# A change to a kernel

A Trainium2 kernel in Tile. Each change is traced through the code before it is run; then its result is given, and at the end why.

## The inputs

From the reference program:

~~~python
D_MODEL = 1024
BATCH = 1
SEQ = 256
DEPTH = 2
CHUNK = 64
N_META = 16
N_EVEN = (DEPTH + 1) // 2
N_ODD = DEPTH // 2
EPS = 1e-6
D_FF = 4 * D_MODEL
HG_HEADS = 4
HG_K = 128
HG_V = (D_MODEL // 2) // HG_HEADS
HG_KW = HG_HEADS * HG_K
HG_VW = HG_HEADS * HG_V
MLA_HEADS = 4
NOPE = 128
ROPE = 64
V_DIM = (D_MODEL // 2) // MLA_HEADS
QK_DIM = NOPE + ROPE
Q_RANK = 256
KV_RANK = 256
ROPE_THETA = 10000.0
Q_BLOCK = 128
IN_SPLITS = (HG_KW, 2 * HG_KW, 2 * HG_KW + HG_VW, 2 * HG_KW + 2 * HG_VW,
             2 * HG_KW + 2 * HG_VW + Q_RANK, 2 * HG_KW + 2 * HG_VW + Q_RANK + KV_RANK)
IN_COLS = 2 * HG_KW + 2 * HG_VW + Q_RANK + KV_RANK + ROPE
POOL_WINDOWS = (2, 4, 8, 16)
POOL_GROUPS = len(POOL_WINDOWS)
POOL_G = D_MODEL // POOL_GROUPS
N_A_LAYERS = DEPTH // 2
N_B_LAYERS = DEPTH - N_A_LAYERS
CONV_WIDTH = 3
N_HEADS = 8
HEAD_DIM = D_MODEL // (2 * N_HEADS)
V_HEAD_DIM = 2 * HEAD_DIM
QK_WIDTH = N_HEADS * 2 * HEAD_DIM
V_WIDTH = N_HEADS * V_HEAD_DIM
PLE_DIM = 256
def setup_inputs(seed=0):
    out = dict(first_inputs(seed))
    for name, value in second_inputs(seed + 1).items():
        if name != "x":
            out[name + "_2"] = value
    return out
def setup_inputs(seed=0):
    import zlib
    import numpy as np
    out = dict(_drawn_inputs(seed))
    spreads = {}
    factors = {'mlp_norm': 8.31,
     'hgrn_out_norm': 33.159,
     'mla_q_a_norm': 8.0,
     'mla_kv_a_norm': 8.0,
     'q_norm': 8.0,
     'k_norm': 8.0,
     'g_pre_ple_2': 41.216,
     'g_subln_2': 171.904,
     'pool_scale': 18.729,
     'g_pre_mix_2': 6.242,
     'g_post_mix_2': 36.174,
     'g_pre_ffn_2': 17.832,
     'g_post_ffn_2': 38.2,
     'g_post_ple_2': 38.679,
     'g_kv_2': 8.0,
     'rel_bias_2': 7.839,
     'diff_lambda_2': 4.13}
    for name, (base, spread) in spreads.items():
        noise = np.random.default_rng([zlib.crc32(name.encode()), seed]).standard_normal(out[name].shape)
        drawn = base * np.exp(spread * noise) if base else spread * noise
        out[name] = __import__('jax').numpy.asarray(drawn.astype(out[name].dtype))
    for name, factor in factors.items():
        out[name] = (out[name] * factor).astype(out[name].dtype)
    return out
~~~

## The kernel

This version passes the check below. Parts that the changes do not touch are left out, as marked.

~~~python
from contextlib import ExitStack
import math
import numpy as np
import concourse.bass as bass
import concourse.tile as tile
from concourse import mybir
from concourse._compat import with_exitstack
F32 = mybir.dt.float32
F32R = mybir.dt.float32r
I32 = mybir.dt.int32
AF = mybir.ActivationFunctionType
ALU = mybir.AluOpType
AX = mybir.AxisListType
PSUM = mybir.MemoryType.PSUM if hasattr(mybir, "MemoryType") else bass.MemoryType.PSUM
P = 128
D = 1024
KB = D // P
NM = 16
L = 272
FF = 4096
FF2 = 2816
NF2 = FF2 // P
EPS = 1e-6
NEG = -1.0e30
LAMBDA_INIT = 0.8 - 0.6 * math.exp(-0.3 * 1)
HP = 600
FFN_ORDER = [4, 0, 5, 1, 6, 2, 7, 3] + list(range(8, NF2))
SC_ORDER = (3, 0, 4, 1, 2, 5, 6, 7)
SC_FIRST = ((0, 1), (0, 2), (0, 0), (1, 1), (1, 2), (1, 0), (2, 1), (2, 2))
LEVELS = (32, 16, 8, 4, 2, 1)
def _blk(w, k, m):
    return w[k * P:(k + 1) * P, m * P:(m + 1) * P]
def _swap(w):
    half = w.shape[-1] // 2
    return np.concatenate([w[..., half:], w[..., :half]], axis=-1)
def _in_tile(w, t):
    if t == "kr":
        kr = w[:, 2560:2624]
        cols = np.concatenate([_swap(kr), kr], axis=1)
    else:
        c0 = {"q": 0, "f": 512, "v": 1024, "g": 1536, "cq": 2048, "ckv": 2304}[t[:-1]] + P * int(t[-1])
        cols = w[:, c0:c0 + P]
    return np.concatenate([_blk(cols, k, 0) for k in range(KB)], axis=1)
def _up(w, m):
    return np.concatenate([_blk(w, k, m) for k in range(KB)], axis=1)
def _q_up(w, pair):
    out = []
    for h in (2 * pair, 2 * pair + 1):
        c = w[:, 192 * h:192 * h + 192]
        rope = c[:, P:192]
        r2 = np.concatenate([_swap(rope), rope], axis=1)
        out += [_blk(c, 0, 0), _blk(c, 1, 0), _blk(r2, 0, 0), _blk(r2, 1, 0)]
    return np.concatenate(out, axis=1)
def _kv_k(w):
    return np.concatenate([_blk(w, k, 2 * h) for h in range(4) for k in range(2)], axis=1)
def _kv_v(w):
    v = np.concatenate([w[:, 256 * h + P:256 * h + 256] for h in range(4)], axis=1)
    return np.concatenate([v[:P], v[P:]], axis=1)
def _rows(w, k):
    return w[k * P:(k + 1) * P]
ORDER = ("L16 cq ckv kr Q0 L32 L8 K0 K1 RK Q1 KR L2 L1 v2 kd RQ v0 vv v3 v1 L4 S0 eb vt S2 st H1 S1 g2 g1 H0 g0 g3").split()
ON_POOL = (5, 7, 9, 11, 12, 13, 16, 23, 25, 28, 29, 30, 31, 32)
SEG_IN = {"cq": ["cq0", "cq1"], "ckv": ["ckv0", "ckv1"], "kr": ["kr"], **{f"{a}{j}": [f"{a}{j}"] for j in range(4) for a in "vg"}}
def weight_plan():
    plan = []
    def add(key, fn):
        plan.append((key, fn))
    def ins(ts):
        for t in ts:
            add(("in", t), lambda a, t=t: _in_tile(a["w_in"][0], t))
# ... lines 71 to 93 left out
    def proj(i):
        for k in range(2):
            add(("proj", i, k), lambda a, i=i, k=k: _rows(a["w_ple_proj_2"][i], k))
# ... lines 97 to 102 left out
    def ffn(i):
        for k in range(KB):
            add(("ffu", i, k), lambda a, k=k: np.concatenate(
                [_rows(a["w_ffn_up_2"][i], k)[:, 0:512], _rows(a["w_ffn_up_2"][i], k)[:, FF2:FF2 + 512]], axis=1))
        for f in range(4, NF2):
            add(("gate", i, f), lambda a, f=f: _up(a["w_ffn_up_2"][i], f))
            add(("upp", i, f), lambda a, f=f: _up(a["w_ffn_up_2"][i], NF2 + f))
        for k in range(NF2):
            add(("ffd", i, k), lambda a, k=k: _rows(a["w_ffn_down_2"][i], k))
        for k in range(KB):
            add(("pleg", i, k), lambda a, k=k: _rows(a["w_ple_gate_2"][i], k))
# ... lines 114 to 130 left out
    ffn(1)
    return plan
def _fm(v):
    v = np.asarray(v)
    return v.reshape(-1, P).T
COLS = {}
def pack_cols(a):
    out, off = [], 0
    def add(name, m):
        nonlocal off
        m = np.asarray(m)
        COLS[name] = (off, m.shape[1])
        out.append(m)
        off += m.shape[1]
    def rope(g):
        r = g[P:]
        return np.concatenate([_swap(r), r])[:, None]
    for i in range(2):
        add(f"mix_norm{i}", _fm(a["mix_norm"][i]))
# ... lines 150 to 153 left out
    add("kva", _fm(a["mla_kv_a_norm"][0]))
    add("qn", np.asarray(a["q_norm"][0])[:P, None])
    add("qr", rope(np.asarray(a["q_norm"][0])))
    add("kn", np.asarray(a["k_norm"][0])[:P, None])
    add("kr", rope(np.asarray(a["k_norm"][0])))
    add("pscale", _fm(a["pool_scale"][0]))
# ... lines 160 to 162 left out
            add(f"fc{i}_{t}", _fm(a["w_ffn_conv_2"][i, t]))
    return np.ascontiguousarray(np.concatenate(out, axis=1))
ROWS = ["g_pre_mix_2", "g_post_mix_2", "g_pre_ffn_2", "g_post_ffn_2", "g_pre_ple_2", "g_post_ple_2"]
def pack_rows(a):
    rows = [np.asarray(a[n])[i] for n in ROWS for i in range(2)] + [np.asarray(a["g_kv_2"])]
    return np.ascontiguousarray(np.stack(rows))
def row_of(name, i=0):
    return 12 if name == "g_kv_2" else 2 * ROWS.index(name) + i
def const_tables():
    s = np.arange(P)[:, None]
    t = np.arange(P)[None, :]
    parts, where, off = [], {}, 0
    def add(name, m):
        nonlocal off
        where[name] = (off, m.shape[1])
        parts.append(m.astype(np.float32))
        off += m.shape[1]
    add("eye", s == t)
    add("rope_rows", (s >= 64) & (t >= 0))
    add("fold", s % 64 == t)
    add("mask0", s == t)
    for m in LEVELS:
        add(f"mask{m}", (s // 64 == t // 64) & (s // (2 * m) == t // (2 * m)) & (s % (2 * m) < m) & (t % (2 * m) >= m))
    half = 32
    inv = 10000.0 ** (-np.arange(half, dtype=np.float32) / np.float32(half))
    ang = np.arange(L, dtype=np.float32)[None, :] * inv.astype(np.float32)[:, None]
    cos, sin = np.cos(ang), np.sin(ang)
    add("cs", np.concatenate([-sin, sin, cos, cos], axis=0))
    add("anti", s + t == P - 1)
    return np.ascontiguousarray(np.concatenate(parts, axis=1)), where
def bucket_table():
    dist = np.arange(256)
    ratio = np.maximum(dist, 1).astype(np.float32) / np.float32(16)
    large = 16 + (np.log(ratio).astype(np.float32) / np.float32(math.log(128 / 16)) * np.float32(16)).astype(np.int32)
    large = np.minimum(large, 31)
    bucket = np.where(dist < 16, dist, large)
    hot = np.zeros((33, 384), np.float32)
    for e in range(383):
        d = 255 - e
        hot[bucket[d] if d >= 0 else 32, e] = 1.0
    hot[32, 383] = 1.0
    return hot
CONSTS, CWHERE = const_tables()
NCONST = CONSTS.shape[1] - P
@with_exitstack
def tile_forward(ctx: ExitStack, tc: tile.TileContext, wts, hT_in, pT_in, cols_in, rows_in, gsub_in, lam_in,
                 relb_in, consts_in, hot_in, out, dbg=None, stop=None):
    nc = tc.nc
    V, S, G, T = nc.vector, nc.scalar, nc.gpsimd, nc.tensor
    plan = [k for k, _ in weight_plan()]
    const = ctx.enter_context(tc.tile_pool(name="const", bufs=1, reuse_waits="tile"))
    dram = ctx.enter_context(tc.tile_pool(name="dram", bufs=1, space=bass.MemoryType.DRAM))
    banks = {}
    def psum_pool(stack, name, nmm, nsm, nacc):
        banks["pool"] = stack.enter_context(
            tc.tile_pool(name=name, bufs=1, space=bass.MemoryType.PSUM, reuse_waits="tile"))
        banks["n"] = {"mm": nmm, "sm": nsm, "acc": nacc}
    def ps(name="mm", tag="mm"):
        return banks["pool"].tile([P, 512], F32, tag=tag, name=name, bufs=banks["n"][tag])
    def sm(name="sm"):
        return ps(name, "sm")
    cols = const.tile([P, cols_in.shape[1]], F32, name="cols")
    eye = const.tile([P, P], F32, name="eye")
    eps = const.tile([P, 1], F32, name="eps")
    V.memset(eps, EPS)
    mhalf = const.tile([P, 12], F32, name="mhalf")
    V.memset(mhalf, -0.5)
    def col(name, j=0, n=1):
        o = COLS[name][0] + j
        return cols[:, o:o + n]
    rawp = ctx.enter_context(tc.tile_pool(name="rawp", bufs=4))
    splitA = ctx.enter_context(tc.tile_pool(name="splitA", bufs=5))
    FIRST = 2
    class Stream:
        def __init__(self):
            self.parts, self.raw = {}, {}
            self.done = self.used = self.loaded = 0
            self.wide = None
            self.cap = len(plan)
            self.cuts = {0: (slice(0, 512), slice(512, 1024))}
            self.between = lambda c: None
            self.limit = max(i for i, k in enumerate(plan) if k[0] == "out") + 1 + FIRST
            self.ahead = 4
        def widen(self, pool):
            self.wide, self.first, self.limit, self.ahead = pool, self.limit, len(plan), 6
        def load(self, upto):
            while self.loaded < min(upto, self.limit):
                n = self.loaded
                src = self.raw[n] = rawp.tile([P, 1024], F32, tag="raw", name="raw")
                for c in self.cuts.get(n, (slice(0, 1024),)):
                    nc.sync.dma_start(src[:, c], wts[n][:, c])
                    self.between(c.stop)
                self.loaded += 1
        def emit(self, upto):
            while self.done < min(upto, self.limit, self.cap):
                n = self.done
                self.load(n + 1)
                src = self.raw.pop(n)
                pool = splitA if self.wide is None or (n - self.first) % 8 >= 3 else self.wide
                hi = pool.tile([P, 1024], F32R, tag="hi", name="hi")
                lo = pool.tile([P, 1024], F32R, tag="lo", name="lo")
                for c in self.cuts.get(n, (slice(0, 1024),)):
                    S.activation(hi[:, c], src[:, c], AF.Copy)
                    (G if n in ON_POOL else V).tensor_tensor(lo[:, c], src[:, c], hi[:, c].bitcast(F32), ALU.subtract)
                self.parts[n] = (hi, lo)
                self.done += 1
            if self.cap < len(plan):
                self.load(min(upto, self.done + 4))
        def get(self, *key):
            n = self.used
            assert plan[n] == key, (plan[n], key)
            self.used += 1
            self.emit(n + 1 + self.ahead)
            return self.parts.pop(n)
    ws = Stream()
    def mm3(o, wh, wl, xh, xl, start, stop):
        T.matmul(o, wh, xh, start=start, stop=False)
        T.matmul(o, wh, xl, start=False, stop=False)
        T.matmul(o, wl, xh, start=False, stop=stop)
    def mm3a(o, xh, xl, wh, wl, start, stop):
        T.matmul(o, xh, wh, start=start, stop=False)
        T.matmul(o, xh, wl, start=False, stop=False)
        return T.matmul(o, xl, wh, start=False, stop=stop)
    def split(hi, lo, src, eng=V):
        ins = S.activation(hi, src, AF.Copy)
        return ins, eng.tensor_tensor(lo, src, hi.bitcast(F32), ALU.subtract)
    TG = ((0, NM), (NM, NM + P), (NM + P, L))
    blk1 = ExitStack()
    main1 = blk1.enter_context(tc.tile_pool(name="main1", bufs=1, reuse_waits="tile"))
    h = main1.tile([P, KB, L], F32, name="h")
    uh = main1.tile([P, KB, L], F32R, name="uh")
    ul = main1.tile([P, KB, L], F32R, name="ul")
    R2 = main1.tile([P, L], F32, name="R2")
    mixs = ExitStack()
    ps1 = ExitStack()
    psum_pool(ps1, "ps1", 2, 6, 0)
    nc.sync.dma_start(cols, cols_in)
    nc.sync.dma_start(h[:, 0:2, :], hT_in[:, 0:2, :])
    ws.between = lambda c: c == 512 and nc.sync.dma_start(h[:, 2:4, :], hT_in[:, 2:4, :])
    ws.emit(1)
    ws.between = lambda c: None
    nc.sync.dma_start(h[:, 4:8, :], hT_in[:, 4:8, :])
    ws.emit(4)
    S.preload_act_table_set("natural_log_exp_and_others")
    ctabp = mixs.enter_context(tc.tile_pool(name="ctab", bufs=1, reuse_waits="tile"))
    ctab = ctabp.tile([P, NCONST], F32, name="ctab")
    nc.sync.dma_start(ctab, consts_in[:, 0:NCONST])
    V.tensor_copy(eye, ctab[:, CWHERE["eye"][0]:CWHERE["eye"][0] + P])
    def ct(name):
        o, n = CWHERE[name]
        return ctab[:, o:o + n]
    ones = const.tile([P, P], F32, name="ones")
    V.memset(ones, 1.0)
    zero = const.tile([P, 1], F32, name="zero")
    V.memset(zero, 0.0)
    def rstd_exp(o, src, n):
        S.activation(o, src, AF.Ln, bias=eps, scale=1.0 / n)
        S.activation(o, o, AF.Exp, scale=-0.5)
    mx = mixs.enter_context(tc.tile_pool(name="mx", bufs=1, reuse_waits="tile"))
    def T4(name, dt=F32):
        return mx.tile([P, 4 * L], dt, tag="T4", name=name, bufs=13)
    def row1(name, tag="row", bufs=4):
        return mx.tile([P, L], F32, tag=tag, name=name, bufs=bufs)
    def row(name):
        return rowp.tile([P, L], F32, tag="row", name=name, bufs=4)
    rowp = mx
    def v4(t):
        return t.rearrange("p (h t) -> p h t", h=4)
    def hs(t, j, n=1):
        return t[:, j * L:(j + n) * L]
    def hg_split(m, gname, t0=0):
        S.activation(uh[:, m, t0:], h[:, m, t0:], AF.Copy, scale=col(gname, m))
        V.scalar_tensor_tensor(ul[:, m, t0:], h[:, m, t0:], col(gname, m), uh[:, m, t0:].bitcast(F32), ALU.mult, ALU.subtract)
    smask = T4("smask")
    G.memset(smask, 1.0)
    G.memset(v4(smask)[:, :, 0:1], 0.0)
    G.memset(v4(smask)[:, :, NM:L].rearrange("p h (n g) -> p h n g", g=64)[:, :, :, 0:1], 0.0)
    pss = sm("pss")
    for k in range(KB):
        hg_split(k, "mix_norm0")
    def in_gemm(t):
        wh, wl = ws.get("in", t)
        o = ps("z" + t, "sm" if t[0] == "f" else "mm")
        for k in range(KB):
            mm3(o[:, :L], wh[:, k * P:(k + 1) * P], wl[:, k * P:(k + 1) * P], uh[:, k, :], ul[:, k, :], k == 0, k == KB - 1)
        return o[:, :L]
    zf = [in_gemm(f"f{j}") for j in range(3)]
    sqs = [T4("sq0"), T4("sq0")]
    for i in range(2):
        S.activation(sqs[i], h[:, 4 * i:4 * i + 4, :].rearrange("p k t -> p (k t)"), AF.Square)
    V.tensor_tensor(sqs[0], sqs[0], sqs[1], ALU.add)
    V.tensor_tensor(hs(sqs[0], 0, 2), hs(sqs[0], 0, 2), hs(sqs[0], 2, 2), ALU.add)
    for k in range(2):
        T.matmul(pss[:, :L], ones, hs(sqs[0], k), start=k == 0, stop=k == 1)
    r0 = mx.tile([P, L], F32, name="r0")
    rstd_exp(r0, pss[:, :L], D)
    def in_tile(t, dst):
        V.tensor_tensor(dst, in_gemm(t), r0, ALU.mult)
    lbw = mx.tile([P, 4], F32, name="lbw")
    lbs = mx.tile([P, 4], F32, name="lbs")
    lb = mx.tile([P, 4], F32, name="lb")
    l1m = mx.tile([P, 4], F32, name="l1m")
    V.tensor_tensor(lbw, col("lb", 0, 4), col("lb", 0, 4), ALU.subtract)
    S.activation(lbw, lbw, AF.Exp)
    V.reciprocal(lbs, lbw)
    V.tensor_tensor(lbw, lbw, lbs, ALU.mult)
    V.tensor_tensor(lb, lbw, lbw, ALU.subtract)
    S.activation(l1m, lb, AF.Ln, bias=1.0, scale=-1.0)
    kT, Ab, Eg = T4("kT"), T4("Ab"), T4("Eg")
    b = T4("b")
    for pair in range(2):
        F, A, E, B_ = (hs(t, 2 * pair, 2) for t in (kT, Ab, Eg, b))
        for j in range(2):
            V.tensor_tensor(hs(kT, 2 * pair + j), zf[2 * pair + j] if 2 * pair + j < 3 else in_gemm("f3"), r0, ALU.mult)
        S.activation(A, F, AF.Abs)
        S.activation(A, A, AF.Exp, scale=-1.0)
        S.activation(A, A, AF.Ln, bias=1.0)
        V.scalar_tensor_tensor(A, F, 0.0, A, ALU.min, ALU.subtract)
        V.tensor_scalar(E, F, -1.0, 80.0, ALU.mult, ALU.min)
        S.activation(E, E, AF.Exp)
        for j in range(2 * pair, 2 * pair + 2):
# ... lines 384 to 394 left out
    att = [mx.tile([n, 4, n], F32, name=f"att{i}") for i, n in enumerate((NM, P, P))]
# ... lines 396 to 400 left out
            def right(t):
                return t if m == 0 else t.rearrange("p (b g) -> p b g", g=2 * m)[:, :, m:2 * m]
# ... lines 403 to 414 left out
    def level(m):
        X = T4("X")
        QK = T4("QK")
        if m >= 16:
            def parts(t):
                w = v4(t)[:, :, NM:L].rearrange("p h (n g) -> p h n g", g=2 * m)
                return w[:, :, :, 0:m], w[:, :, :, m:2 * m], w[:, :, :, m - 1:m]
        else:
            def parts(t):
                w = t.rearrange("p (n g) -> p n g", g=2 * m)
                return w[:, :, 0:m], w[:, :, m:2 * m], w[:, :, m - 1:m]
# ... lines 426 to 457 left out
    krs = mx.tile([P, L], F32, name="krs")
    krr = mx.tile([P, L], F32, name="krr")
    def rotary_key():
        in_tile("kr", krz)
        S.activation(krs, krz, AF.Square)
        V.scalar_tensor_tensor(krm, krz, col("kr"), ct("cs"), ALU.mult, ALU.mult)
        pf = sm("pf")
        T.matmul(pf[:, :L], ct("fold"), krm, start=True, stop=True)
        S.activation(krr, pf[:, :L], AF.Copy)
# ... lines 467 to 469 left out
    QN, QR, KN, KR, RK, RQ = [], [], [], [], [], []
    rqk = mx.tile([P, 24], F32, name="rqk")
    def heads_rstd(sq, scale, bias, c0):
        pq = sm("prq")
        for hd in range(4):
            for gi, (a0, a1) in enumerate(TG):
                c = 3 * hd + gi
                T.matmul(pq[:, c:c + 1], sq[:, hd * L + a0:hd * L + a0 + P], ones[:, 0:1], start=True, stop=True)
        r = rqk[:, c0:c0 + 12]
        V.tensor_scalar(r, pq[:, 0:12], scale, bias, ALU.mult, ALU.add)
        G.tensor_tensor(r, r, mhalf, ALU.pow)
        return [r[:, 3 * hd:3 * hd + 3] for hd in range(4)]
# ... lines 482 to 498 left out
    def query_heads(i):
# ... lines 500 to 504 left out
        for hd in (2 * i, 2 * i + 1):
# ... lines 506 to 521 left out
            t = mx.tile([P, L], F32, name=f"QR{hd}")
            S.activation(t, pf[:, :L], AF.Copy)
            QR.append(t)
    def scaled_keys():
        for hd in range(4):
            pr = sm("prk")
            for gi, (a0, a1) in enumerate(TG):
                n = a1 - a0
                T.matmul(pr[:, a0:a1], RK[hd][:, gi:gi + 1].to_broadcast([P, P]), eye[:, 0:n], start=True, stop=True)
            V.tensor_tensor(KN[hd], pr[:, :L], KN[hd], ALU.mult)
            t = mx.tile([P, L], F32, name=f"KR{hd}")
            V.tensor_tensor(t, pr[:, :L], krr, ALU.mult)
            KR.append(t)
    vatt = []
    def values():
        ch, cl = lat["ckv"]
        wvh, wvl = ws.get("kvv", 0)
        for gi, (a0, a1) in enumerate(TG):
            o = sm("pvv")
            for k in range(2):
                mm3a(o, ch[:, k, a0:a0 + P], cl[:, k, a0:a0 + P], wvh[:, k * 512:(k + 1) * 512], wvl[:, k * 512:(k + 1) * 512],
                     k == 0, k == 1)
            t = mx.tile([P, 512], F32, name=f"vatt{gi}")
            S.activation(t, o, AF.Copy)
            vatt.append(t)
    ptm = mx.tile([P, 512], F32, name="ptm")
    G.memset(ptm, 0.0)
    def softmax_group(gi):
# ... lines 550 to 554 left out
        mxv = mx.tile([n, 4], F32, tag="mxv", name="mxv", bufs=2)
        smv = mx.tile([n, 4], F32, tag="smv", name="smv", bufs=2)
# ... lines 557 to 568 left out
        for hd in heads:
            V.tensor_scalar(prv[:, hd, :], prv[:, hd, :], smv[:, hd:hd + 1], None, ALU.mult)
            pt = sm("ptr")
            for ki in range(gi + 1):
# ... lines 573 to 589 left out
    def to_tokens(src, name):
        res = []
        for gi, (a0, a1) in enumerate(TG):
            n = a1 - a0
            pt = sm("pt")
            for j in range(4):
                T.transpose(pt[0:n, j * P:(j + 1) * P], src[:, j * L + a0:j * L + a1], eye)
            d = mx.tile([n, 512], F32, name=f"{name}{gi}")
            S.activation(d, pt[0:n, :], AF.Copy)
            res.append(d)
        return res
    tok = {}
    eb, kd, qe = T4("eb"), T4("kd"), T4("qe")
    elast = mx.tile([P, 4, 4], F32, name="elast")
    def decay():
        S.activation(eb, b, AF.Exp)
        G.tensor_tensor(qe, q, eb, ALU.mult)
        V.tensor_copy(elast.unsqueeze(3), v4(eb)[:, :, NM:L].rearrange("p h (n g) -> p h n g", g=64)[:, :, :, 63:64])
    def decayed_keys():
        bm, br = v4(b)[:, :, 0:NM], v4(b)[:, :, NM:L].rearrange("p h (n g) -> p h n g", g=64)
        V.tensor_tensor(v4(kd)[:, :, 0:NM], bm[:, :, NM - 1:NM].to_broadcast([P, 4, NM]), bm, ALU.subtract)
        V.tensor_tensor(v4(kd)[:, :, NM:L].rearrange("p h (n g) -> p h n g", g=64),
                        br[:, :, :, 63:64].to_broadcast([P, 4, 4, 64]), br, ALU.subtract)
        S.activation(kd, kd, AF.Exp)
        G.tensor_tensor(kd, kd, kT, ALU.mult)
        tok["k"] = to_tokens(kd, "ktok")
    states = [None]
    def state(gi, p0, cn):
        pst = sm("pst")
# ... lines 619 to 622 left out
        ns = mx.tile([P, 512], F32, tag="st", name="st", bufs=3)
        if st is None:
            S.activation(ns, pst, AF.Copy)
        else:
            for hd in range(4):
                V.scalar_tensor_tensor(ns[:, hd * P:(hd + 1) * P], st[:, hd * P:(hd + 1) * P],
                                       elast[:, hd, len(states) - 2:len(states) - 1], pst[:, hd * P:(hd + 1) * P],
                                       ALU.mult, ALU.add)
        states.append(ns)
    def all_states():
        for c in ((0, 0, NM), (1, 0, 64), (1, 64, 64), (2, 0, 64)):
            state(*c)
    on = T4("on")
    def linear_group(gi):
# ... lines 637 to 655 left out
        yield
    ea = [None, (T4("eah", F32R), T4("eal", F32R))]
    soft = {}
    def run(gen):
        for _ in gen:
            pass
    def scores_2():
        soft[2] = softmax_group(2)
        next(soft[2])
    seg = {"cq": lambda: latent("cq", "qa"), "ckv": lambda: latent("ckv", "kva"), "kr": rotary_key,
           "KR": scaled_keys, "RK": lambda: RK.extend(heads_rstd(lat["sqk"], 1.0 / 192, EPS, 12)), "RQ": lambda: RQ.extend(heads_rstd(lat["sqq"], 1.0, 192.0 * EPS, 0)),
           "vv": values, "vt": lambda: tok.update(v=to_tokens(vT, "vtok")), "eb": decay, "kd": decayed_keys, "st": all_states, "S2": scores_2}
    for i in range(2):
# ... lines 669 to 682 left out
    next(lin)
    done = next(soft[2])
    with tc.issue_after(done.ins):
        silu = S.activation(sg, sg, AF.Silu)
    with tc.issue_after(silu.ins):
# ... lines 688 to 693 left out
    class SumSq:
        def __init__(self, t0, tag="mm"):
            self.o = ps("pssq", tag)
            self.t0, self.n = t0, 0
        def add(self, m):
            if self.n == 0:
                sq = self.sum = rowp.tile([P, L], F32, tag="sqsum", name="sqsum", bufs=1)
            else:
                sq = row("sqh")
            S.activation(sq[:, self.t0:], h[:, m, self.t0:], AF.Square)
            self.n += 1
            if 1 < self.n < KB:
                G.tensor_tensor(self.sum[:, self.t0:], self.sum[:, self.t0:], sq[:, self.t0:], ALU.add)
            self.sq = sq
        def total(self):
            for i, t in enumerate((self.sum, self.sq)):
                T.matmul(self.o[:, self.t0:L], ones, t[:, self.t0:], start=i == 0, stop=i == 1)
            return self.o[:, :L]
# ... lines 712 to 746 left out
    splitB = ctx.enter_context(tc.tile_pool(name="splitB", bufs=3, side="right", reuse_waits="tile"))
    ws.widen(splitB)
    xp = ctx.enter_context(tc.tile_pool(name="xp", bufs=1, side="right", reuse_waits="tile"))
    x = [xp.tile([P, D], F32, name=f"x{t}") for t in range(2)]
    def gain(name, i=0):
        g = xp.tile([P, D], F32, tag="gain", name="gain", bufs=2)
        nc.sync.dma_start(g, rows_in[row_of(name, i)].partition_broadcast(P))
        return g
    tmp1 = blk1.enter_context(tc.tile_pool(name="tmp1", bufs=1, reuse_waits="tile"))
    rowp = tmp1
    def open_hidden(name):
        st = ExitStack()
        pool = st.enter_context(tc.tile_pool(name=name, bufs=1, reuse_waits="tile"))
        return st, [[pool.tile([P, 8, L], F32R, name=f"a{c}{i}") for i in range(4)] for c in "hl"]
    hid, (ah, al) = open_hidden("hid0")
    def relu_sq(o, m, t0):
        t = tmp1.tile([P, L], F32, tag="rl", name="rl", bufs=3)
        S.activation(t[:, t0:], o[:, t0:L], AF.Relu)
        S.activation(t[:, t0:], t[:, t0:], AF.Square)
        split(ah[m // 8][:, m % 8, t0:], al[m // 8][:, m % 8, t0:], t[:, t0:])
    def up_gemm(i, m, t0):
        wh, wl = ws.get(f"up{i}", m)
        o = ps("pup")
        for k in range(KB):
            mm3(o[:, t0:L], wh[:, k * P:(k + 1) * P], wl[:, k * P:(k + 1) * P], uh[:, k, t0:], ul[:, k, t0:], k == 0, k == KB - 1)
        relu_sq(o, m, t0)
    def split_p(raw, parts):
        split(parts[:, 0:512], parts[:, 512:1024], raw)
        return [parts[:, 512 * j:512 * j + 512].rearrange("p (k t) -> p k t", k=2) for j in range(2)]
    biasD = dram.tile([KB, 384], F32, name="biasD")
    def bias_rows():
        relb = xp.tile([33, KB], F32, name="relb")
        V.memset(relb[32:33, :], NEG)
        nc.gpsimd.dma_start(relb[0:32, :], relb_in)
        hot = tmp1.tile([33, 384], F32, tag="hot", name="hot", bufs=1)
        nc.gpsimd.dma_start(hot, hot_in)
        pe = ps("pbias")
        T.matmul(pe[0:KB, 0:384], relb, hot, start=True, stop=True)
        evec = tmp1.tile([KB, 384], F32, tag="hot", name="evec", bufs=1)
        S.activation(evec, pe[0:KB, 0:384], AF.Copy)
        nc.gpsimd.dma_start(biasD, evec)
    nlam = xp.tile([P, 1], F32, name="nlam")
    def minus_lambda():
        lv = xp.tile([1, 256], F32, name="lv")
        nc.gpsimd.dma_start(lv, lam_in)
        lp = xp.tile([1, 2, 64], F32, name="lp")
        lvv = lv.rearrange("p (a b c) -> p a b c", a=2, b=2)
        V.tensor_tensor(lp, lvv[:, :, 0, :], lvv[:, :, 1, :], ALU.mult)
        ls = xp.tile([1, 2], F32, name="ls")
        V.tensor_reduce(ls, lp, AX.X, ALU.add)
        S.activation(ls, ls, AF.Exp)
        l1 = xp.tile([1, 2], F32, name="l1")
# ... lines 799 to 813 left out
    praw = xp.tile([P, D], F32, tag="gain", name="pin", bufs=2)
    for i in range(2):
        nc.gpsimd.dma_start(praw[:, i * 512:(i + 1) * 512], pT_in[i].rearrange("p k t -> p (k t)"))
    p0 = split_p(praw[:, 0:512], xp.tile([P, D], F32R, tag="gain", name="pin", bufs=2))
    ss = None
    for m in range(KB):
        o = ps("pdn")
# ... lines 821 to 825 left out
        t = tmp1.tile([P, L], F32, tag="rl", name="dn", bufs=3)
        V.tensor_tensor(t, o[:, :L], R2, ALU.mult)
        V.tensor_tensor(h[:, m, :], h[:, m, :], t, ALU.add)
        if ss is None:
            ss = SumSq(0)
        ss.add(m)
# ... lines 832 to 838 left out
    biasT = dram.tile([P, KB, 256], F32, name="biasT")
    pool_st = ExitStack()
    tmp2 = pool_st.enter_context(tc.tile_pool(name="tmp2", bufs=1, reuse_waits="tile"))
    def bias_tables():
        anti = tmp2.tile([P, P], F32, name="anti")
        nc.gpsimd.dma_start(anti, consts_in[:, NCONST:NCONST + P])
        for i in range(4):
            hank = tmp2.tile([P, 2, 256], F32, tag="hank", name="hank", bufs=4)
            nc.scalar.dma_start(hank, bass.AP(biasD.tensor, biasD.offset + 768 * i, [[1, P], [384, 2], [1, 256]]))
            pf = ps("pflip", "acc")
            T.matmul(pf, anti, hank, start=True, stop=True)
            bsb = tmp2.tile([P, 512], F32, tag="bsb", name="bsb", bufs=2)
            S.activation(bsb, pf, AF.Copy)
            nc.scalar.dma_start(biasT[:, 2 * i:2 * i + 2, :], bsb.rearrange("p (h c) -> p h c", h=2))
    wp = [ws.get("pool", 0), ws.get("pool", 1)]
    zs, wins = {}, {}
    def windows(g, eng):
        win, w = zs[g], 1
        while w < 2 << g:
            nw = tmp2.tile([P, 2, L], F32, tag=f"wp{g // 2}", name="wp", bufs=4)
            lo_ = 2 * w - 1
            eng.tensor_tensor(nw[:, :, lo_:], win[:, :, lo_:], win[:, :, lo_ - w:L - w], ALU.add)
            win, w = nw, 2 * w
        wins[g] = win, w
    r1 = None
    for g in (2, 3, 0, 1):
        wh, wl = wp[g // 2]
        z = zs[g] = tmp2.tile([P, 2, L], F32, name=f"zp{g}")
# ... lines 867 to 873 left out
        if r1 is None:
            r1 = tmp2.tile([P, L], F32, name="rp")
# ... lines 876 to 881 left out
    prj = [[dram.tile([P, D], F32, name=f"prj{i}{t}") for t in range(2)] for i in range(2)]
    def proj(i, ph, pl, pe):
        w = [ws.get("proj", i, k) for k in range(2)]
        for t in range(2):
            for n in range(2):
                o = ps("pprj", "acc")
                for k in range(2):
                    mm3a(o, ph[:, k, t * P:(t + 1) * P], pl[:, k, t * P:(t + 1) * P], w[k][0][:, n * 512:(n + 1) * 512],
                         w[k][1][:, n * 512:(n + 1) * 512], k == 0, k == 1)
                S.activation(pe[2 * t + n], o, AF.Copy)
                nc.scalar.dma_start(prj[i][t][:, n * 512:(n + 1) * 512], pe[2 * t + n])
    pes = [tmp2.tile([P, 512], F32, name=f"pe{n}") for n in range(8)]
    proj(0, *p0, pes[0:4])
    p1 = split_p(praw[:, 512:1024], tmp2.tile([P, D], F32R, name="p1"))
# ... lines 896 to 924 left out
    r2t = [tmp1.tile([P, 1], F32, name=f"r2t{t}") for t in range(2)]
    po = ps("pst1")
    for m in range(KB):
        sq = row("sqh")
        S.activation(sq[:, NM:], h[:, m, NM:], AF.Square)
        if m == 0:
            ssum = tmp1.tile([P, L], F32, name="ssum")
# ... lines 932 to 938 left out
    marks = []
    def act_gemm(key, nk, xh, xl, tail, mid=lambda: None, last=False, bound=True, at={}):
        acc = [[ps(f"acc{t}", "acc") for _ in range(2)] for t in range(2)]
        held = {}
        if bound:
            ws.cap = ws.used + nk + 8 - tail
        def one(t, k, ns=(0, 1)):
            wh, wl = held[k]
            for n in ns:
                ins = mm3a(acc[t][n], xh(k, t), xl(k, t), wh[:, n * 512:(n + 1) * 512],
                           wl[:, n * 512:(n + 1) * 512], k == 0, k == nk - 1)
            return ins
# ... lines 951 to 955 left out
        for k in range(nk - tail, nk):
            held[k] = ws.get(*key, k)
            if k in at:
                at[k]()
            one(0, k)
        mid()
# ... lines 962 to 969 left out
            for k in range(4):
                T.transpose(pt[:, k * P:(k + 1) * P], h[:, 4 * i + k, NM + t * P:NM + (t + 1) * P], eye)
            S.activation(x[t][:, i * 512:(i + 1) * 512], pt, AF.Copy)
    acc = act_gemm(("dn1",), FF // P, lambda k, t: ah[k // 8][:, k % 8, NM + t * P:NM + (t + 1) * P],
                   lambda k, t: al[k // 8][:, k % 8, NM + t * P:NM + (t + 1) * P], 6)
    H2 = (slice(0, 512), slice(512, 1024))
    def halves(src):
        return src if isinstance(src, list) else [src[:, n] for n in H2]
    x01 = [xp.tile([P, 1], F32, name=f"x01{t}") for t in range(2)]
    for t in range(2):
        V.tensor_copy(x01[t], r2t[t])
    def fin_mlp(t, then):
        for i, n in enumerate(H2):
            V.scalar_tensor_tensor(x[t][:, n], acc[t][i], x01[t], x[t][:, n], ALU.mult, ALU.add)
            then(i)
    fin_mlp.lead = 1
    hid.close()
    blk1.close()
    def dump():
        for t in range(2):
            nc.sync.dma_start(dbg[t * P:(t + 1) * P, :], x[t])
    if stop == "h1":
        for t in range(2):
            fin_mlp(t, lambda i: None)
        return dump()
    t2 = ctx.enter_context(tc.tile_pool(name="t2", bufs=1, reuse_waits="tile"))
    up_ = ctx.enter_context(tc.tile_pool(name="u2", bufs=1, reuse_waits="tile"))
    def big(name):
        return t2.tile([P, D], F32, tag="xn", name=name, bufs=4)
    def row_rstd(src, between=lambda ins: None):
        s = t2.tile([P, 4], F32, tag="ss", name="ss", bufs=4)
        junk = t2.tile([P, 512], mybir.dt.bfloat16, tag="junk", name="junk", bufs=1)
        for i, v in enumerate(halves(src)):
            square = S.activation(junk, v, AF.Square, accum_out=s[:, i:i + 1])
            if i == 0:
                between(square)
        V.tensor_scalar(s[:, 2:3], s[:, 0:1], 1.0 / D, EPS, ALU.mult, ALU.add)
        V.scalar_tensor_tensor(s[:, 3:4], s[:, 1:2], 1.0 / D, s[:, 2:3], ALU.mult, ALU.add)
        r = t2.tile([P, 1], F32, tag="rs", name="rs", bufs=8)
        G.tensor_tensor(r, s[:, 3:4], mhalf[:, 0:1], ALU.pow)
        return r, square
    def new_u(name):
        return (up_.tile([P, KB, 256], F32R, tag="uh", name=name + "h", bufs=1),
                up_.tile([P, KB, 256], F32R, tag="ul", name=name + "l", bufs=1))
    def features_of(u, t, i, xn):
        pt = ps("ptf")
        for k in range(4):
            T.transpose(pt[:, k * P:(k + 1) * P], xn[:, (4 * i + k) * P:(4 * i + k + 1) * P], eye)
        pv = pt.rearrange("p (k t) -> p k t", k=4)
        with tc.high_priority(offset=HP):
            return split(u[0][:, 4 * i:4 * i + 4, t * P:(t + 1) * P], u[1][:, 4 * i:4 * i + 4, t * P:(t + 1) * P], pv)
    def normed(t, g, r=None):
        xn = big("xn")
        for n in H2:
            if r is None:
                V.tensor_tensor(xn[:, n], x[t][:, n], g[:, n], ALU.mult)
            else:
                V.scalar_tensor_tensor(xn[:, n], x[t][:, n], r, g[:, n], ALU.mult, ALU.mult)
        return xn
    def lay_out(u, xns):
        for t in range(2):
            for i in range(2):
                features_of(u, t, i, xns[t])
    def post_norm(src, t, g, then):
        y = big("y")
        v = halves(src)
        V.tensor_tensor(y[:, H2[1]], v[1], g[:, H2[1]], ALU.mult)
        r, square = row_rstd(src, lambda ins: V.tensor_tensor(y[:, H2[0]], v[0], g[:, H2[0]], ALU.mult))
        for i, n in enumerate(H2):
            V.scalar_tensor_tensor(x[t][:, n], y[:, n], r, x[t][:, n], ALU.mult, ALU.add)
            then(i)
        return square
    def post_fin(acc, g):
        def fin(t, then):
            return post_norm(acc[t], t, g, then)
        fin.lead = 3
        return fin
    def boundary(fin, u, g):
        rr, xns = [], {}
        def scaled(t):
            def then(i):
                if i == 0:
                    xns[t] = big("xn")
                V.tensor_tensor(xns[t][:, H2[i]], x[t][:, H2[i]], g[:, H2[i]], ALU.mult)
            return then
        for t in range(2):
            with ExitStack() as order:
                if t == 1:
                    for ins in laid:
                        order.enter_context(tc.issue_after(ins.ins))
                with tc.high_priority(offset=HP):
                    square = fin(t, scaled(t))
            def prepare(n, ins):
                with ExitStack() as order:
                    if ins is not None:
                        order.enter_context(tc.issue_after(ins.ins))
                    ws.emit(ws.used + n)
            if t == 0:
                ws.cap = len(plan)
                prepare(fin.lead + 8 - len(marks), square)
                with tc.high_priority(offset=HP), tc.issue_after(marks[fin.lead].ins):
                    laid = [features_of(u, 0, i, xns[0]) for i in range(2)][1]
                prepare(5, laid[0])
            else:
                prepare(8, square)
            rr.append(row_rstd(x[t])[0])
        return rr, {k: lambda k=k: features_of(u, 1, k - 4, xns[1]) for k in (4, 5)}
    def half(a, t):
        return a[:, :, t * P:(t + 1) * P]
    def ws_tile(key, u, o):
        wh, wl = ws.get(*key)
        for k in range(KB):
            mm3(o, wh[:, k * P:(k + 1) * P], wl[:, k * P:(k + 1) * P], u[0][:, k, :], u[1][:, k, :], k == 0, k == KB - 1)
        return o
    def first_tiles(key, ux, rr, at, u, g):
        xns = []
        at[6] = lambda: xns.extend(normed(t, g, rr[t]) for t in range(2))
        def mid():
            lay_out(u, xns)
        acc = act_gemm(key, KB, lambda k, t: half(ux[0], t)[:, k], lambda k, t: half(ux[1], t)[:, k], KB, mid, bound=False, at=at)
        tok = []
        for t in range(2):
            y = big("ft")
            for i, n in enumerate(H2):
                S.activation(y[:, n], acc[t][i], AF.Copy, scale=rr[t])
            tok.append(y)
        def block(n):
            o = ps("pfb", "acc")[:, 0:256]
            for t in range(2):
                T.transpose(o[:, t * P:(t + 1) * P], tok[t][:, n * P:(n + 1) * P], eye)
            return o
        return block
    def conv(dst, src, names, j):
        S.activation(dst, src, AF.Copy, scale=col(names + "2", j))
        V.scalar_tensor_tensor(dst[:, 1:], src[:, 0:255], col(names + "1", j), dst[:, 1:], ALU.mult, ALU.add)
        V.scalar_tensor_tensor(dst[:, 2:], src[:, 0:254], col(names + "0", j), dst[:, 2:], ALU.mult, ALU.add)
    def short_conv(fin):
        g = gain("g_pre_mix_2", 0)
        hs = ExitStack()
        hp = hs.enter_context(tc.tile_pool(name="hidc", bufs=1, reuse_waits="tile"))
        sh = hp.tile([P, KB, 256], F32R, name="sh")
        sl = hp.tile([P, KB, 256], F32R, name="sl")
        rr, at = boundary(fin, (sh, sl), g)
        gp = gain("g_post_mix_2", 0)
        def tail(j, pc, pu, pb):
            gc = t2.tile([P, 256], F32, tag="f1", name="gc", bufs=3)
            S.activation(gc, pc, AF.Copy)
            V.tensor_tensor(gc, pu, gc, ALU.mult)
            y = t2.tile([P, 256], F32, tag="f2", name="y", bufs=3)
            conv(y, gc, "sc", j)
            V.tensor_tensor(y, pb, y, ALU.mult)
            split(sh[:, j, :], sl[:, j, :], y)
        u = new_u("sc")
        block = first_tiles(("sc8",), (sh, sl), rr, at, u, g)
        for j in SC_ORDER:
            outs = []
            for part in (1, 2, 0):
                if (j, part) in SC_FIRST:
                    outs.append(block(SC_FIRST.index((j, part))))
                else:
                    outs.append(ws_tile(("sci", j, part), u, ps("psc")[:, 0:256]))
            tail(j, *outs)
        acc = act_gemm(("sco",), KB, lambda k, t: half(sh, t)[:, k], lambda k, t: half(sl, t)[:, k], KB)
        hs.close()
        return post_fin(acc, gp)
    def conv_ffn(i, fin):
        g = gain("g_pre_ffn_2", i)
        hs = ExitStack()
        hp = hs.enter_context(tc.tile_pool(name="hidf", bufs=1, reuse_waits="tile"))
        fa = [hp.tile([P, NF2 - KB, 256], F32R, name="fa" + c) for c in "hl"]
        ux = [hp.tile([P, KB, 256], F32R, name="fb" + c) for c in "hl"]
        def fpart(c, f):
            return fa[c][:, f, :] if f < NF2 - KB else ux[c][:, f - (NF2 - KB), :]
        rr, at = boundary(fin, ux, g)
        gp = gain("g_post_ffn_2", i)
        def gate_tail(f, pg):
            a = t2.tile([P, 256], F32, tag="f1", name="a", bufs=3)
            conv(a, pg, f"fc{i}_", f)
            S.activation(a, a, AF.Silu)
            return a
        def up_tail(f, pu, a):
            c = t2.tile([P, 256], F32, tag="f2", name="c", bufs=3)
            conv(c, pu, f"fc{i}_", NF2 + f)
            G.tensor_tensor(c, c, a, ALU.mult)
            split(fpart(0, f), fpart(1, f), c, G)
        u = new_u("ff")
        block = first_tiles(("ffu", i), ux, rr, at, u, g)
        for f in FFN_ORDER:
            a = gate_tail(f, block(f) if f < 4 else ws_tile(("gate", i, f), u, ps("pg")[:, 0:256]))
            up_tail(f, block(4 + f) if f < 4 else ws_tile(("upp", i, f), u, ps("pu")[:, 0:256]), a)
        acc = act_gemm(("ffd", i), NF2, lambda k, t: fpart(0, k)[:, t * P:(t + 1) * P],
                       lambda k, t: fpart(1, k)[:, t * P:(t + 1) * P], 6)
        hs.close()
        return post_fin(acc, gp)
    def ple(i, fin):
        g = gain("g_pre_ple_2", i)
        hs = ExitStack()
        hp = hs.enter_context(tc.tile_pool(name="pjp", bufs=1, reuse_waits="tile"))
        u = [hp.tile([P, KB, 256], F32R, name="pl" + c) for c in "hl"]
        rr, at = boundary(fin, u, g)
        gp = gain("g_post_ple_2", i)
        pj = []
        for t in range(2):
            w = hp.tile([P, D], F32, name=f"pj{t}")
            nc.sync.dma_start(w, prj[i][t])
            pj.append(w)
        acc = act_gemm(("pleg", i), KB, lambda k, t: half(u[0], t)[:, k], lambda k, t: half(u[1], t)[:, k], KB, last=i == 1, at=at)
        def done(t, then):
            s = big("sgm")
            for i, n in enumerate(H2):
                S.activation(s[:, n], acc[t][i], AF.Sigmoid, scale=rr[t])
                V.tensor_tensor(s[:, n], s[:, n], pj[t][:, n], ALU.mult)
            square = post_norm(s, t, gp, then)
            if t == 1:
                hs.close()
            return square
        done.lead = 4
        return done
    def diff_attention(fin):
        gkv = gain("g_kv_2")
        gq = gain("g_pre_mix_2", 1)
        u = new_u("kv")
        rr, at = boundary(fin, u, gkv)
        att_s = ExitStack()
        ap_ = att_s.enter_context(tc.tile_pool(name="attp", bufs=1, reuse_waits="tile"))
        uo = (ap_.tile([P, KB, 256], F32R, name="uoh"), ap_.tile([P, KB, 256], F32R, name="uol"))
        uq = (ap_.tile([P, KB, 256], F32R, name="uqh"), ap_.tile([P, KB, 256], F32R, name="uql"))
        Rb = ap_.tile([P, 256], F32, name="Rb")
        xqs = []
        at[6] = lambda: xqs.extend(normed(t, gq) for t in range(2))
        def queries():
            lay_out(uq, xqs)
            pr = ps("prr")
            for t in range(2):
                T.matmul(pr[:, t * P:(t + 1) * P], rr[t].to_broadcast([P, P]), eye, start=True, stop=True)
            S.activation(Rb, pr[:, 0:256], AF.Copy)
        rq = [ap_.tile([P, 1], F32, name=f"rq{t}") for t in range(2)]
        for t in range(2):
            V.tensor_scalar(rq[t], rr[t], 0.125, None, ALU.mult)
        gs = ap_.tile([P, P], F32, name="gs")
        nc.gpsimd.dma_start(gs, gsub_in[0].partition_broadcast(P))
        V.tensor_scalar(gs, gs, 1.0 - LAMBDA_INIT, None, ALU.mult)
        acc = act_gemm(("wv",), KB, lambda k, t: half(u[0], t)[:, k], lambda k, t: half(u[1], t)[:, k], KB, queries, bound=False, at=at)
        vk = [ap_.tile([P, D], F32, name=f"vk{t}") for t in range(2)]
        for t in range(2):
            for i, n in enumerate(H2):
                S.activation(vk[t][:, n], acc[t][i], AF.Copy, scale=rr[t])
        gp = gain("g_post_mix_2", 1)
        kts, qts, ats, pos, ons = {}, {}, {}, {}, {}
        def kq(key, hd, uu, store, tag):
            o = ws_tile((key, hd), uu, ps("pkq")[:, 0:256])
            d = ap_.tile([P, 256], F32, tag=tag, name=tag, bufs=3)
            if key == "wk":
                V.tensor_tensor(d, o, Rb, ALU.mult)
            else:
                S.activation(d, o, AF.Copy)
            store[hd] = d
        def softmax(hd):
            kt, qt = kts.pop(hd), qts.pop(hd)
            biasb = ap_.tile([P, 256], F32, tag="biasb", name="biasb", bufs=2)
            nc.sync.dma_start(biasb, biasT[:, hd, :])
            for t in range(2):
                n = (t + 1) * P
                sc = [ps("scr", "acc")[:, 0:n] for _ in range(2)]
                for m in range(2):
                    T.matmul(sc[m], qt[64 * m:64 * m + 64, t * P:(t + 1) * P], kt[64 * m:64 * m + 64, 0:n],
                             start=True, stop=True)
                lg = ap_.tile([P, 2 * n], F32, tag=f"lg{t}", name="lg", bufs=4 - t)
                lgv = lg[:, 0:2 * n].rearrange("p (m c) -> p m c", m=2)
                for m in range(2):
                    V.scalar_tensor_tensor(lgv[:, m, :], sc[m], rq[t], biasb[:, 256 - n:256], ALU.mult, ALU.add)
                mv = ap_.tile([P, 2], F32, tag="mv", name="mv", bufs=4)
                V.tensor_reduce(mv, lgv, AX.X, ALU.max, negate=True)
                sm = ap_.tile([P, 2], F32, tag="sm", name="sm", bufs=4)
                for m in range(2):
                    S.activation(lgv[:, m, :], lgv[:, m, :], AF.Exp, bias=mv[:, m:m + 1], accum_out=sm[:, m:m + 1])
                V.reciprocal(sm, sm)
                V.tensor_tensor(sm[:, 1:2], sm[:, 1:2], nlam, ALU.mult)
                S.activation(lgv[:, 1, :], lgv[:, 1, :], AF.Copy, scale=sm[:, 1:2])
                V.scalar_tensor_tensor(lgv[:, 0, :], lgv[:, 0, :], sm[:, 0:1], lgv[:, 1, :], ALU.mult, ALU.add)
                ats[hd, t] = lgv
        def pv(hd):
            if hd % 2 == 0:
                pos[hd // 2] = ps("pov")
            po = pos[hd // 2].rearrange("p (e t d) -> p e t d", e=2, t=2)
            pt = ps("pta")
            for i, (t, kk) in enumerate(((0, 0), (1, 0), (1, 1))):
                T.transpose(pt[:, i * P:(i + 1) * P], ats[hd, t][:, 0, kk * P:(kk + 1) * P], eye)
            ptb = ap_.tile([P, 384], F32, tag="ptb", name="ptb2", bufs=2)
            S.activation(ptb, pt[:, 0:384], AF.Copy)
            for i, (t, kk) in enumerate(((0, 0), (1, 0), (1, 1))):
                T.matmul(po[:, hd % 2, t, :], ptb[:, i * P:(i + 1) * P], vk[kk][:, hd * P:(hd + 1) * P],
                         start=(kk == 0), stop=(kk == t))
        def subln(pair):
            po = pos.pop(pair).rearrange("p (a d) -> p a d", a=4)
            sq = ap_.tile([P, 4, P], F32, tag="sq4", name="sq4", bufs=1)
            S.activation(sq, po, AF.Square)
            s4 = ap_.tile([P, 4], F32, tag="s4", name="s4", bufs=2)
            V.tensor_reduce(s4, sq, AX.X, ALU.add)
            V.tensor_scalar(s4, s4, 1.0 / P, EPS, ALU.mult, ALU.add)
            G.tensor_tensor(s4, s4, mhalf[:, 0:4], ALU.pow)
            on = ap_.tile([P, 4, P], F32, tag="on", name="on", bufs=1)
            for a_ in range(4):
                V.scalar_tensor_tensor(on[:, a_, :], po[:, a_, :], s4[:, a_:a_ + 1], gs, ALU.mult, ALU.mult)
            ons[pair] = on
        def features(pair):
            on = ons.pop(pair)
            pt = ps("ptn")
            for a_ in range(4):
                T.transpose(pt[:, a_ * P:(a_ + 1) * P], on[:, a_, :], eye)
            split(uo[0][:, 2 * pair:2 * pair + 2, :].rearrange("p k t -> p (k t)"),
                  uo[1][:, 2 * pair:2 * pair + 2, :].rearrange("p k t -> p (k t)"), pt)
        for i in range(KB + 3):
            if i < KB:
                kq("wk", i, u, kts, "kt")
                kq("wq", i, uq, qts, "qt")
            if 1 <= i <= KB:
                softmax(i - 1)
            if i >= 3:
                pv(i - 3)
                if i % 2 == 0:
                    subln((i - 3) // 2)
                elif 5 <= i < KB:
                    features((i - 5) // 2)
        acc = act_gemm(("wo",), KB, lambda k, t: half(uo[0], t)[:, k], lambda k, t: half(uo[1], t)[:, k], KB,
                       at={4: lambda: features(2), 6: lambda: features(3)})
        att_s.close()
        return post_fin(acc, gp)
    fin = fin_mlp
    for name, fn in (("x0mix", short_conv), ("x0ffn", lambda f: conv_ffn(0, f)), ("x0", lambda f: ple(0, f)),
                     ("x1mix", diff_attention), ("x1ffn", lambda f: conv_ffn(1, f)), ("x1", lambda f: ple(1, f))):
        fin = fn(fin)
        if stop == name and name != "x1":
            for t in range(2):
                fin(t, lambda i: None)
            return dump()
    for t in range(2):
        fin(t, lambda i, t=t: nc.sync.dma_start(out[t * P:(t + 1) * P, H2[i]], x[t][:, H2[i]]))
def pack_inputs(a):
    a = {k: np.asarray(v) for k, v in a.items()}
# ... lines 1310 to 1326 left out
def kernel(**inputs):
    import concourse.bacc as _bacc
    import concourse.tile as _tile
    from concourse.bass_utils import run_bass_kernel_spmd as _run
    arrays = pack_inputs(inputs)
    nc = _bacc.Bacc("TRN2", target_bir_lowering=False, num_devices=1)
    aps = {n: nc.dram_tensor(n, v.shape, mybir.dt.from_np(v.dtype), kind="ExternalInput").ap() for n, v in arrays.items()}
    out = nc.dram_tensor("out_0_dram", (256, D), F32, kind="ExternalOutput").ap()
    with _tile.TileContext(nc) as tc:
        tile_forward(tc, out=out, **aps)
    r = _run(nc, [arrays], core_ids=[0])
    return r.results[0]["out_0_dram"].reshape(1, 256, D)
~~~

## The check

Each version is built for the chip and then run in the instruction-level simulator with its race detector on. The run must end, and the outputs must be finite and agree with the reference within bounds. A version can fail by a data race, a semaphore race, a deadlock, NaN or inf, wrong values, a read of memory that it has not written, or a refusal by the build. The simulator fills memory that was never written with NaN and refuses most reads of bytes that still belong to an earlier tile. Tile gives a tile its slot at its first write; tiles of one tag take their slots in the order in which the code first writes them, while other ready work may be reordered; a deadlock over slots is found when the kernel is built. The race detector takes semaphore waits and drains, with what follows from them, as order. Queue order serves between TensorE's matmuls and transposes, except in the row-tile case below; on another engine it does not order a compute instruction's write after an earlier compute instruction's read, whatever the distance. It also counts as data races, when nothing orders them, two engines on one PSUM bank and 32-partition quadrant, reads included; two matmuls from different row tiles of one tiling mode into one bank and quadrant; and two Pool instructions in which different Q7 cores both read or both write the same 16 partitions, the cores being counted from each operand's start partition. A wait on an engine's compute instruction covers its earlier compute instructions. Most reads of SBUF or PSUM bytes last written under another tensor's name are refused, padding included.

## Change 1, to the kernel above

~~~diff
--- before.py
+++ after.py
@@ -266,8 +266,8 @@
                     (G if n in ON_POOL else V).tensor_tensor(lo[:, c], src[:, c], hi[:, c].bitcast(F32), ALU.subtract)
                 self.parts[n] = (hi, lo)
                 self.done += 1
-            if self.cap < len(plan):
-                self.load(min(upto, self.done + 4))
+            if self.wide is not None:
+                self.load(self.done + 4)
         def get(self, *key):
             n = self.used
             assert plan[n] == key, (plan[n], key)
@@ -1073,7 +1073,7 @@
             else:
                 prepare(8, square)
             rr.append(row_rstd(x[t])[0])
-        return rr, {k: lambda k=k: features_of(u, 1, k - 4, xns[1]) for k in (4, 5)}
+        return rr, {fin.lead + 1 + i: lambda i=i: features_of(u, 1, i, xns[1]) for i in range(2)}
     def half(a, t):
         return a[:, :, t * P:(t + 1) * P]
     def ws_tile(key, u, o):
@@ -1196,7 +1196,7 @@
         uq = (ap_.tile([P, KB, 256], F32R, name="uqh"), ap_.tile([P, KB, 256], F32R, name="uql"))
         Rb = ap_.tile([P, 256], F32, name="Rb")
         xqs = []
-        at[6] = lambda: xqs.extend(normed(t, gq) for t in range(2))
+        at[7] = lambda: xqs.extend(normed(t, gq) for t in range(2))
         def queries():
             lay_out(uq, xqs)
             pr = ps("prr")
~~~

### Trace

1. The diff, hunk by hunk.
 - `Stream.emit`: the trailing prefetch is now gated on `self.wide is not None` and reaches `done + 4` without `upto`. It touches tag "raw" (4 slots), the sync queue and `wts[n]`.
 - `boundary`: the returned keys change from 4, 5 to `fin.lead + 1 + i`, with argument `i` instead of `k - 4`. It touches the tile "ptf" (tag "mm") in PSUM, `u` for t=1, and `xns[1]`.
 - `diff_attention`: `at[6]` becomes `at[7]`. It touches `xqs` and tag "xn".

2. Raw slots. Does the prefetch ever hold five raw tiles? `load` stops at `min(upto, self.limit)`. With done = d it fills up to index d+3, so d..d+3 are live: four tiles, `bufs=4`. Tile d+3 takes the slot of d-1, whose hi and lo reads were already written in the loop. Next trip: `load(n + 1)` is a no-op, `raw.pop(n)` leaves three, and the tail adds d+4, which reuses d's slot after its split. At the end `limit` is `len(plan)`, so `wts[n]` stays in bounds. Closed by `self.done += 1` preceding the call.

3. Before `ws.widen`, `wide` is None and no prefetch happens. The old gate was also closed then in the printed code: `cap` starts at `len(plan)`, and the printed lines that lower it are inside `act_gemm`, first called later. The `limit` before widening is therefore not affected, and `cuts` concerns only n=0.

4. Can the earlier loads block the sync queue in a cycle? A load of d+3 waits for split d-1, whose hi/lo slot follows period 8 (5 in `splitA`, 3 in `splitB`), hence part d-9. After `prepare(8, square)`, done = used+8; the furthest load, used+11, waits for split used+7, which needs part used-1. That part belongs to the finished previous GEMM, so `gp = gain(...)` behind it can proceed.

5. Inside an `act_gemm` with tail 8 from base b, `get` at k=2 asks up to b+9, so split b+8 needs b+0, held until the t=1 pass. The raw load of b+12 then waits for that split. Does the t=1 pass need a sync DMA written later? Its operands are held weights b..b+7, already loaded, and `u`, made from `x` and `g`, loaded before `boundary`. In attention `gq` also precedes it; `biasb` comes after the GEMM. No edge returns. The split ahead of `features_of` on ScalarE is not ready, while the features are ready work with high priority; that relation existed at the old keys too, but what closes it is that the features need neither b+8's slot nor its data.

6. The new keys by hand. `fin_mlp.lead = 1` gives 2, 3 in `short_conv`. `post_fin` gives lead 3, so 4, 5 for both `conv_ffn` calls and both `ple` calls. `done.lead = 4` gives 5, 6 for `diff_attention`. Does `at[6]` in `first_tiles` overwrite a feature step? It is reached from `short_conv` (2, 3) and `conv_ffn` (4, 5), so no. In attention the normalisation has moved to 7, so 6 survives.

7. All these GEMMs pass nk = 8 and tail `KB` = 8, so `range(nk - tail, nk)` visits 0..7 and every key fires. The body of the t=1 pass is partly left out, but the printed loop calls only `one(0, k)`, reading t=0 columns. `features_of(u, 1, i, ...)` writes columns 128..255 of blocks 4i..4i+3. For i=0 and 1 that covers all eight blocks, before `mid()`.

8. Does `xqs` exist in time? `queries` is `mid`, after k=7; `xqs.extend` has run. Tag "xn", 4 slots, order: s0, y0, xn0, s1, y1, xn1, xq0, xq1. xq0 takes xn0's slot (read by `laid`), xq1 takes s1's (read by `post_norm`). xn1 in y0's slot is read at 5 and 6. No collision.

9. At k=2 in `short_conv`, TensorE meets transposes needing `xns[1]` sooner. Those need `fin_mlp(1)`, which reads the old acc[1] and follows `laid`; neither needs k=2 or k=3 of the new GEMM. It costs a stall at most. Tile orders the PSUM bank between transpose and split.

10. The riskiest new access is the unconditional raw load, closed by four live tiles and by split d-1 preceding load d+3. The key collision at 6 is closed by the move to 7. The forecast is a pass, with residual doubt over slot scheduling.

Verdict before the run: it passes the check (chance of passing: 87 in 100).

### Result

The version passed the check. It also gave the right result on a Trainium2 chip.

## Why change 1 passed

A near version read memory that it had not written, or went out of bounds:

~~~text
RuntimeError: Attempt to read data for sbuf tensor kvh_9640 (id: 1233) accessed memory that's potentially conflicting with
  - ffh_7430 (line 1012, id: 957)
~~~

From that version to this one:

~~~diff
--- before.py
+++ after.py
@@ -267,6 +267,6 @@
                 self.parts[n] = (hi, lo)
                 self.done += 1
-            if self.cap < len(plan):
-                self.load(min(upto, self.done + 4))
+            if self.wide is not None:
+                self.load(self.done + 4)
         def get(self, *key):
             n = self.used
@@ -1197,5 +1197,5 @@
         Rb = ap_.tile([P, 256], F32, name="Rb")
         xqs = []
-        at[6] = lambda: xqs.extend(normed(t, gq) for t in range(2))
+        at[7] = lambda: xqs.extend(normed(t, gq) for t in range(2))
         def queries():
             lay_out(uq, xqs)
~~~

The place easiest to break is the shared dictionary `at` in `diff_attention`. Its `fin` is the `done` of `ple`, with `done.lead = 4`, so `fin.lead + 1 + i` gives keys 5 and 6. Key 6 carries `features_of(u, 1, 1, xns[1])`, which writes blocks 4 to 7, columns 128 to 255, of `u`. `at[7] = lambda: xqs.extend(...)` leaves that entry alone and still runs before `mid()`, where `queries` uses `xqs`.

The near version already had the new keys but kept `at[6] = ...`, which replaced that entry. Those columns of `kvh` were then never written, although the t=1 half of the `wv` GEMM reads them. `new_u` gives `kvh` tag "uh" with `bufs=1`, the slot `ffh` had used. The message names exactly this pair: a read of `kvh_9640` over bytes of `ffh_7430`. The rule, that most reads of SBUF or PSUM bytes last written under another tensor's name are refused, comes from the check and the message.

In the kernel before the change, keys 4 and 5 kept the features clear of 6. In `conv_ffn` the lead is 3, giving 4 and 5, and in `short_conv` it is 1, giving 2 and 3, so `at[6]` in `first_tiles` hits nothing. The prefetch lines also differ from the near version, but the message does not concern raw tiles.

The trace in hindsight. Step 6 decided it, by computing keys 5 and 6 for attention and seeing that 6 survives; step 8 confirmed `xqs` and the four "xn" slots. Step 5 is too broad: "The raw load of b+12 then waits for that split" is false where `bound` is true. There `ws.cap` is b + 8 + 8 - 8 = b+8, so split b+8 is not emitted inside the GEMM and the last load is b+11. Step 5 also rests partly on the left-out part of `act_gemm`. Step 10 ranks the raw load above the key collision; the near run shows the collision was the live danger. The pass, on simulator and chip, settles the slot-scheduling doubt for this version.

To carry over. When callbacks kept in a dictionary get computed keys, work out the keys for every caller and compare them with each fixed key written later into the same dictionary; an overwritten entry here removed the only write of part of a tile.
